# A change to a kernel

A Trainium2 kernel in Tile. Each change is traced through the code before it is run; then its result is given, and at the end why.

## The inputs

From the reference program:

~~~python
D_MODEL = 2048
BATCH = 1
SEQ = 256
DEPTH = 4
N_MIXERS = 3
RMS_EPS = 1e-6
RWKV_HEAD_DIM = 64
RWKV_HEADS = D_MODEL // RWKV_HEAD_DIM
DECAY_LORA = 96
AAA_LORA = 96
MV_LORA = 64
RWKV_LN_EPS = 64e-5
ATT_HEAD_DIM = 128
DILATED_CONFIG = ((128, 1), (512, 4), (2048, 16))
ATT_GROUPS = len(DILATED_CONFIG)
ATT_HEADS_PER_GROUP = D_MODEL // (2 * ATT_HEAD_DIM)
ATT_BRANCH = ATT_HEADS_PER_GROUP * ATT_HEAD_DIM
ATT_QKV = 3 * ATT_GROUPS * ATT_BRANCH
ATT_BLOCK = 128
ROPE_THETA = 500000.0
ROPE_DIM = ATT_HEAD_DIM // 4
POOL_WINDOWS = (2, 4, 8, 16)
POOL_WIDTH = D_MODEL
POOL_GROUP = POOL_WIDTH // len(POOL_WINDOWS)
DEPTH_2 = 2
EPS = 1e-6
GRID_W = 64
HEAD_DIM = 128
ATTN_HEADS = D_MODEL // 256
KV_HEADS = max(1, ATTN_HEADS // 4)
ATTN_WIDTH = ATTN_HEADS * HEAD_DIM
KV_WIDTH = KV_HEADS * HEAD_DIM
Q_BLOCK = 128
ROPE_THETA_2 = 10000.0
ROPE_HALF = HEAD_DIM // 2
LRU_WIDTH = D_MODEL // 2
LRU_BLOCKS = 8
LRU_BLOCK = LRU_WIDTH // LRU_BLOCKS
LRU_C = 8.0
CONV_W = 4
def setup_inputs(seed=0):
    out = dict(first_inputs(seed))
    for name, value in second_inputs(seed + 1).items():
        if name != "x":
            out[name + "_2"] = value
    return out
def setup_inputs(seed=0):
    import zlib
    import numpy as np
    out = dict(_drawn_inputs(seed))
    spreads = {}
    factors = {'a_w1': 8.0,
     'a_w2': 8.0,
     'a_lnx_b': 3.488,
     'a_v0': 21.453,
     'b_qn_w': 6.572,
     'b_kn_w': 6.23,
     'q_norm_gain_2': 8.0,
     'k_norm_gain_2': 8.0,
     'lru_ba_2': 5.103,
     'lru_bx_2': 2.967,
     'a_v1': 8.0,
     'a_v2': 7.338}
    for name, (base, spread) in spreads.items():
        noise = np.random.default_rng([zlib.crc32(name.encode()), seed]).standard_normal(out[name].shape)
        drawn = base * np.exp(spread * noise) if base else spread * noise
        out[name] = __import__('jax').numpy.asarray(drawn.astype(out[name].dtype))
    for name, factor in factors.items():
        out[name] = (out[name] * factor).astype(out[name].dtype)
    return out
~~~

## The kernel

This version passes the check below. Parts that the changes do not touch are left out, as marked.

~~~python
import math
from contextlib import ExitStack, contextmanager
import numpy as np
import concourse.bass as bass
import concourse.bacc as bacc
import concourse.tile as tile
from concourse import mybir
from concourse.bass_utils import run_bass_kernel_spmd
F32 = mybir.dt.float32
FR = mybir.dt.float32r
I32 = mybir.dt.int32
AF = mybir.ActivationFunctionType
OP = mybir.AluOpType
AX = mybir.AxisListType
PSUM = bass.MemoryType.PSUM
DRAM = bass.MemoryType.DRAM
T = 256
# ... lines 18 to 24 stand in the diff
    ("lru_bx_2", 2, 8), ("lru_lambda_2", 2, 8),
]
VOFF = {}
_o = 0
for _n, _r, _t in VEC_SPEC:
    VOFF[_n] = _o
    _o += _r * _t
NVEC = _o
def make_consts():
    parts = {}
    p = np.arange(128)
    s = p % 64
    parts["ident"] = np.eye(128)
    t = np.arange(64)
# ... lines 39 to 47 stand in the diff
    parts["reset"] = np.broadcast_to((np.arange(256) % 64 != 0)[None], (128, 256))
    parts["inv"] = np.broadcast_to((500000.0 ** (-np.arange(0, 32, 2) / 32)).astype(np.float32)[None], (128, 16))
    cnt = np.minimum(np.arange(16)[None] + 1, np.array([2, 4, 8, 16])[:, None])
    parts["rcnt"] = np.broadcast_to((1.0 / cnt).reshape(1, 64), (128, 64))
    off, o, arrs = {}, 0, []
    for k, v in parts.items():
        v = np.asarray(v, np.float32)
        off[k] = (o, v.shape[1])
        o += v.shape[1]
        arrs.append(v)
    return np.ascontiguousarray(np.concatenate(arrs, 1)), off
CONSTS, COFF = make_consts()
def make_tables():
    p, t = np.arange(128)[:, None], np.arange(128)[None]
    masks = []
    for dil in (1, 4, 16):
        row = []
        for tt, ss in ((0, 0), (1, 0), (1, 1)):
            d = (p + 128 * tt) - (t + 128 * ss)
            row.append(np.where((d >= 0) & (d <= 128 * dil) & (d % dil == 0), 0.0, -1e30))
        masks.append(np.concatenate(row, 1))
    f = np.where(p <= t, 0.0, 1e30)
    b = np.where(p >= t, 0.0, 1e30)
    odd = np.concatenate([f, 0 * f, 0 * f, b], 1)
    tok = np.arange(256)
    inv = (10000.0 ** (-np.arange(0, 64, 2) / 64)).astype(np.float32)
    ang = np.concatenate([(tok // 64).astype(np.float32)[:, None] * inv, (tok % 64).astype(np.float32)[:, None] * inv], 1)
    ax = np.stack([np.cos(ang.astype(np.float64)), np.sin(ang.astype(np.float64))], 1).reshape(2, 128, 128)
    ax = ax.transpose(1, 0, 2).reshape(128, 256)
    f32 = lambda z: np.ascontiguousarray(z, np.float32)
    return {"t_mask": f32(np.stack(masks)), "t_odd": f32(odd), "t_axial": f32(ax)}
# ... lines 79 to 81 left out
BANKS = {True: {"ps": 3, "tp": 1, "bt": 1, "gm": 2, "gy": 1}, False: {"ps": 4, "tp": 2, "gm": 2}}
# ... lines 83 to 88 left out
class Builder:
    def __init__(self, tc, ctx, I, out):
        self.tc, self.nc, self.ctx, self.I, self.out = tc, tc.nc, ctx, I, out
        e = ctx.enter_context
        self.pools, self.lpools, self.lctx = {}, {}, ctx
# ... lines 94 to 101 left out
        self.ident = self.c("ident")
# ... lines 103 to 109 left out
    def layer(self):
        with ExitStack() as st:
# ... lines 112 to 114 left out
    def spawn(self, gen, after=0.0):
# ... lines 116 to 127 left out
    def pump(self, us):
        self.now += us
        end = self.now
        while self.tasks and min(a[0] for a in self.tasks) <= end:
            self._run()
    def urgent(self, gen):
        while True:
# ... lines 135 to 139 left out
    def drain(self, cond=None):
        while self.tasks and not (cond and cond()):
            self._run()
        assert cond is None or cond()
    def pe(self, us):
        self.now += us
    def c(self, n):
        o, w = COFF[n]
        return self.cst[:, o:o + w]
# ... lines 149 to 151 left out
    def t(self, tag, shape, dt=F32, bufs=2):
        if tag in KEPT:
            assert bufs in (2, KEPT[tag]), tag
            return self.pools[tag].tile(shape, dt, name=tag)
        if tag not in self.lpools:
            self.lpools[tag] = self.lctx.enter_context(
                self.tc.tile_pool(name="p_" + tag, bufs=bufs, reuse_waits="tile"))
        return self.lpools[tag].tile(shape, dt, name=tag)
# ... lines 160 to 166 left out
    def tp(self):
        return self.p("tp", (128, 2, 256))
    def gm(self, shape=(128, 512)):
        return self.p("gm", shape)
    def split(self, hi, lo, src, eng=None):
        self.nc.scalar.copy(hi, src)
        (eng or self.nc.vector).tensor_tensor(lo, src, hi.bitcast(F32), OP.subtract)
    def weights(self, src, shape):
        raw = self.t("wr", shape, F32, 4)
        self.nc.sync.dma_start(raw, src)
        self.wcount += 1
# ... lines 178 to 184 stand in the diff
    def proj(self, w, col0, n, acts, consume, chunks=None, after=None):
        nc = self.nc
        chunks = list(range(len(acts))) if chunks is None else list(chunks)
        pts = [self.p("ps") for _ in range(2)]
        for c in chunks:
            self.drain(lambda: acts[c] is not None)
            ah, al = acts[c]
            for j in range(2):
                r0 = c * 512 + j * 256
                wh, wl = self.weights(w[r0:r0 + 256, col0:col0 + n].rearrange("(k p) n -> p k n", p=128), [128, 2, n])
                for k in range(2):
                    kk = j * 2 + k
                    st = c == chunks[0] and kk == 0
                    sp = c == chunks[-1] and kk == 3
                    for t in range(2):
                        o = pts[t][:, :n]
                        sl = slice(t * 128, t * 128 + 128)
# ... lines 202 to 210 left out
    def to_fm(self, src, nft, consume):
        nc = self.nc
        for fp in range(nft // 2):
            q = self.tp()
            for f in range(2):
                for t in range(2):
                    nc.tensor.transpose(q[:, f, t * 128:t * 128 + 128],
                                        src[:, t, (fp * 2 + f) * 128:(fp * 2 + f) * 128 + 128], self.ident)
# ... lines 219 to 221 left out
    def acts_from(self, src, box, c, scale=None):
        nc = self.nc
        hi, lo = self.act_pair()
        def consume(fp, q):
            if scale is None:
                self.split(hi[:, fp * 2:fp * 2 + 2], lo[:, fp * 2:fp * 2 + 2], q)
                return
            for f in range(2):
                ft = fp * 2 + f
                nc.scalar.activation(hi[:, ft], q[:, f], AF.Copy, scale=scale(ft))
                nc.vector.scalar_tensor_tensor(lo[:, ft], q[:, f], scale(ft), hi[:, ft].bitcast(F32),
                                               OP.mult, OP.subtract)
        yield from self.to_fm(src, 4, consume)
        box[c] = (hi, lo)
# ... lines 236 to 256 left out
    def row_rstd(self, eps=1e-6):
        nc = self.nc
        v = self.t("rs_v", [128, 2], F32, 2)
        nc.vector.tensor_reduce(v, self.ssq, AX.X, OP.add)
# ... lines 261 to 272 left out
        nc, I = self.nc, self.I
# ... lines 274 to 301 left out
    def w_out(self, w, outs, chunks, last=True):
        nc = self.nc
        self.uid += 1
        store = not last or self.following in (0, 1, 2, 3, 4, 5)
        xd = [self.dram.tile([256, 512], F32, name="xd%d_%d" % (self.uid, g)) for g in range(4)] if store else None
        if last:
            self.nxt = State()
        free = 4 - len(outs)
        for g in range(4):
            if last:
                xt = self.t("q4", [128, 2, 512], F32, 8)
                self.x[g] = xt
                xt = [xt[:, 0], xt[:, 1]]
            else:
                xt = [self.t("st", [128, 512], F32, 2) for _ in range(2)]
            for t in range(2):
                nc.sync.dma_start(xt[t], self.xd[g][t * 128:t * 128 + 128, :])
            def add(pts, xt=xt, g=g):
                for t in range(2):
                    nc.vector.tensor_tensor(xt[t], pts[t], xt[t], OP.add)
                    if store:
                        nc.sync.dma_start(xd[g][t * 128:t * 128 + 128, :], xt[t])
                if last:
                    self.row_ssq(g)
            hook = {}
            if last and g == 3:
                for i in range(3):
                    if i - free in chunks:
                        hook[i - free] = self.prep(self.nxt, i)
                    else:
                        self.spawn(self.prep(self.nxt, i))
            self.proj(w, g * 512, 512, outs, add, chunks, hook)
        if last:
            self.spawn(self.prep(self.nxt, 3), 1.0)
            if self.following in (6, None):
                self.drain()
        self.xd = xd
    def finish(self, st, g, li):
# ... lines 340 to 346 left out
        nc.gpsimd.tensor_tensor(o, o, gn.unsqueeze(1).to_broadcast([128, 2, 512]), OP.mult)
        yield 1.0
        if g == 3:
            rstd, _ = self.row_rstd()
            for i in range(4):
                for t in range(2):
                    if i % 2 == t:
                        nc.scalar.activation(self.x[i][:, t], self.x[i][:, t], AF.Copy, scale=rstd[:, t:t + 1])
# ... lines 355 to 357 left out
    def prep_rwkv(self, st, g, li):
        nc = self.nc
        hc = self.t("q4", [128, 4, 256], F32, 8)
        def consume(fp, q):
            for f in range(2):
                ft = fp * 2 + f
                nc.scalar.activation(hc[:, ft], q[:, f], AF.Copy, scale=self.v("norm_w", li, 16, g * 4 + ft))
# ... lines 365 to 368 left out
        while any(h is None for h in st.h):
# ... lines 370 to 372 left out
        for t in range(2):
            nc.vector.tensor_scalar(dg[:, t], self.ident, st.rstd[:, t:t + 1], None, op0=OP.mult)
# ... lines 375 to 379 left out
        nc.scalar.copy(rb, q[:, 0])
        for c in range(4):
            hc = st.h[c]
            nc.vector.tensor_tensor(hc, hc, rb.unsqueeze(1).to_broadcast([128, 4, 256]), OP.mult)
            xc = self.t("q4", [128, 4, 256], F32, 8)
            eng = nc.gpsimd if c else nc.vector
            eng.tensor_tensor(xc[:, :, 1:256], hc[:, :, 0:255], hc[:, :, 1:256], OP.subtract)
            eng.tensor_scalar(xc[:, :, 0:1], hc[:, :, 0:1], -1.0, None, op0=OP.mult)
            st.xx[c] = xc
    def rwkv(self, ia, li):
        nc, I = self.nc, self.I
        st = self.nxt
        self.banks = BANKS[True]
        def mixed(m, j, c, a, slow=False):
            for f in range(2):
                ft = a * 2 + f
                mu = self.v("a_mu", ia * 6 + j, 16, c * 4 + ft)
                if slow:
                    nc.scalar.activation(m[:, f], st.xx[c][:, ft], AF.Copy, scale=mu)
# ... lines 399 to 402 left out
        def mix(j, box, c):
            while st.xx[c] is None:
                yield 0.5
            hi, lo = self.act_pair()
            for a in range(2):
                m = self.t("e2", [128, 2, 256], F32, 7)
                mixed(m, j, c, a)
                self.split(hi[:, a * 2:a * 2 + 2], lo[:, a * 2:a * 2 + 2], m)
            box[c] = (hi, lo)
        mg = self.dram.tile([128, 16, 256], F32, name="mg%d" % ia)
# ... lines 413 to 419 left out
        def take_g(box, c):
            hi, lo = self.act_pair()
            for a in range(2):
                m = self.t("st", [128, 2, 256], F32, 2)
                nc.sync.dma_start(m, mg[:, c * 4 + a * 2:c * 4 + a * 2 + 2])
                self.split(hi[:, a * 2:a * 2 + 2], lo[:, a * 2:a * 2 + 2], m)
            box[c] = (hi, lo)
            yield 0.0
        def lora_w(w1, n):
            w1 = w1.rearrange("(k p) n -> p k n", p=128)
            ws = []
            for a in range(2):
                raw = self.t("wr", [128, 8, n], F32, 4)
                nc.sync.dma_start(raw, w1[:, a * 8:a * 8 + 8])
                hi, lo = self.t("z", [128, 8, n], FR, 4), self.t("z", [128, 8, n], FR, 4)
                self.split(hi, lo, raw)
                ws.append((hi, lo))
# ... lines 437 to 445 left out
        def lora_fin(q, n, tag, func):
# ... lines 447 to 449 left out
            hid[tag] = hd
        hid = {}
        def lora(j, w1, n, tag, func):
            ws = lora_w(w1, n)
            q = self.gm()[0:n, 0:256]
            for c in range(4):
                hl = self.t("GM", [128, 2, 4, 256], FR, 2)
                for a in range(2):
                    m = self.t("e2", [128, 2, 256], F32, 7)
                    mixed(m, j, c, a, True)
                    s = slice(a * 2, a * 2 + 2)
                    nc.scalar.copy(hl[:, 0, s], m)
# ... lines 462 to 465 left out
        def lora_v(box):
            ws = lora_w(I["a_v1"][ia - 1], 64)
            q = self.gm()[0:64, 0:256]
            for c in range(4):
                while box[c] is None:
                    yield 1.0
                lora_mm(q, ws, c, *box[c])
                yield 2.0
            lora_fin(q, 64, "hv", AF.Copy)
        def spill(dst):
            def consume(pts):
                for t in range(2):
                    s = self.t("st", [128, 512], F32, 2)
                    nc.scalar.copy(s, pts[t])
                    nc.sync.dma_start(dst[t * 128:t * 128 + 128, :], s)
            return consume
        scr = {}
        for nm in "krv":
# ... lines 484 to 490 stand in the diff
        for nm, j in (("k", 1), ("r", 0), ("v", 2)):
            nbox = [None] * 4
            for g in range(4):
                hook = {}
                if g == 3:
                    for c in range(4):
                        hook[c] = take_g(nbox, c) if nm == "v" else mix({"k": 0, "r": 2}[nm], nbox, c)
                if nm == "r" and g == 3 and ia > 0:
                    self.drain(lambda: "ha" in hid)
                    self.spawn(lora_v(nbox))
                self.proj(I["a_w_in"][ia, j], g * 512, 512, box, spill(scr[nm][g]), None, hook)
                if nm == "k" and g == 0:
                    self.spawn(lora(4, I["a_w1"][ia], 96, "hw", AF.Tanh))
                if nm == "k" and g == 3:
                    self.spawn(lora(5, I["a_a1"][ia], 96, "ha", AF.Copy))
                if nm == "r" and g == 1:
# ... lines 507 to 516 stand in the diff
                    self.lo_share = 2
                if nm == "v":
                    S["g"][g] = True
            box = nbox
        outs = [None] * 4
        for g in range(4):
            def gate(pts, g=g):
                if S["z"][g] is None:
                    S["z"][g] = self.t("z", [128, 2, 512], F32, 4)
                zt = S["z"][g]
                for hb in range(2):
                    cs = slice(hb * 256, hb * 256 + 256)
                    if not S["done"][g * 2 + hb]:
                        for t in range(2):
                            nc.scalar.activation(zt[:, t, cs], pts[t][:, cs], AF.Tanh, scale=0.5)
                            nc.vector.scalar_tensor_tensor(zt[:, t, cs], zt[:, t, cs], 1.0, pts[t][:, cs], OP.add, OP.mult)
                        continue
                    th = self.t("st", [128, 2, 256], F32, 2)
                    for t in range(2):
                        nc.scalar.activation(th[:, t], pts[t][:, cs], AF.Tanh, scale=0.5)
                        nc.vector.scalar_tensor_tensor(th[:, t], th[:, t], 1.0, pts[t][:, cs], OP.add, OP.mult)
                    nc.vector.tensor_tensor(zt[:, :, cs], zt[:, :, cs], th, OP.mult)
                S["gate"][g] = True
            self.proj(I["a_w_in"][ia, 3], g * 512, 512, box, gate)
        def acts(c):
            while not (S["done"][2 * c] and S["done"][2 * c + 1]):
                yield 1.0
            yield from self.acts_from(S["z"][c], outs, c)
# ... lines 545 to 552 stand in the diff
        for b in range(8):
            while not S["g"][b // 2] or "hv" not in S["hid"] or (b > 0 and not S["ops"][b - 1]):
                yield 1.0
            self.spawn(self.urgent(self.rwkv_block(ia, b)))
            yield PERIOD
    def rwkv_block(self, ia, b):
        nc, I, S = self.nc, self.I, self.S
        scr, hw, ha, hv = S["scr"], S["hid"]["hw"], S["hid"]["ha"], S["hid"]["hv"]
        g, o = b // 2, (b % 2) * 256
        c0 = b * 256
        B2 = [128, 2, 256]
        def load(t, src):
            nc.sync.dma_start(t, src[g][:, o:o + 256].rearrange("(t p) n -> p t n", p=128))
# ... lines 566 to 568 left out
        def lora2(w2, n):
            wt = self.t("lw", [n + 1, 256], F32, 2 - (ia > 0))
            nc.sync.dma_start(wt, w2[:, c0:c0 + 256])
            return wt
        kt = load(self.t("ld", B2, F32, 2), scr["k"])
        kkb = self.bcast(I["a_rows"][ia, b, 0:256], "kkb", 256, 1)
        w2 = lora2(I["a_w2x"][ia], 96)
        a2 = lora2(I["a_a2x"][ia], 96)
        vt = load(self.t("vt", B2, F32, 3), scr["v"])
        if ia > 0:
            v2 = lora2(I["a_v2x"][ia - 1], 64)
            vf = load(tmp(), self.vfirst)
        rt = load(self.t("ld", B2, F32, 2), scr["r"])
        yield 4.0
        kk = self.t("kk", B2, F32, 1)
        nc.vector.tensor_tensor(kk, kt, kkb.unsqueeze(1).to_broadcast([128, 2, 256]), OP.mult)
# ... lines 585 to 587 left out
        nc.vector.tensor_reduce(ss, sq.rearrange("p t (h n) -> p (t h) n", n=64), AX.X, OP.add)
        nc.vector.tensor_scalar(ss, ss, 1e-24, None, op0=OP.max)
        inv = self.rsqrt(ss, 8, "rk")
        kk3 = kk.rearrange("p t (h n) -> p (t h) n", n=64)
        nc.gpsimd.tensor_tensor(kk3, kk3, inv.unsqueeze(2).to_broadcast([128, 8, 64]), OP.mult)
        def lora_out(wt, hid):
            q = self.p("bt", (128, 2, 256))
            for f in range(2):
                nc.tensor.matmul(q[:, f], wt[:, f * 128:f * 128 + 128], hid, start=True, stop=True)
            self.pe(0.9)
            s = tmp()
            nc.scalar.activation(s, q, AF.Tanh, scale=0.5)
            nc.scalar.activation(s, s, AF.Copy, scale=0.5, bias=0.5)
# ... lines 601 to 604 left out
        if ia > 0:
# ... lines 606 to 611 left out
            nc.scalar.activation(th, q, AF.Tanh, scale=0.5)
# ... lines 613 to 621 left out
        nc.vector.tensor_tensor(dd[:, :, 1:65], cum3, mid.to_broadcast([128, 8, 64]), OP.subtract)
        nc.vector.tensor_scalar(dd[:, :, 0:1], mid, -1.0, None, op0=OP.mult)
        ep = self.t("e2", [128, 8, 66], F32, 7)
        nc.scalar.activation(ep[:, :, 0:65], dd[:, :, 0:65], AF.Exp, scale=-C0)
        en = self.t("e2", [128, 8, 64], F32, 7)
        nc.scalar.activation(en, dd[:, :, 1:65], AF.Exp, scale=C0)
        em = self.t("em", [128, 8], F32, 2)
        nc.scalar.activation(em, mid.rearrange("p c a -> p (c a)"), AF.Exp, scale=-C0)
# ... lines 630 to 632 left out
        nc.gpsimd.tensor_tensor(fdb[:, :, 0:3], fd.rearrange("p (f c) -> p f c", c=4)[:, :, 0:3].unsqueeze(3).to_broadcast([128, 2, 3, 2]),
                                self.c("half").unsqueeze(1).unsqueeze(1).to_broadcast([128, 2, 3, 2]), OP.mult)
        yield 6.0
        while b > 1 and not S["chunks"][b - 2]:
# ... lines 637 to 646 left out
        def e4(tl, lo):
            return tl.rearrange("p (q a) n -> p q a n", a=2)[:, :, :, lo:lo + 64]
        def fm(src):
            q = self.p("bt", (128, 2, 256))
            for f in range(2):
                for t in range(2):
                    nc.tensor.transpose(q[:, f, t * 128:t * 128 + 128], src[:, t, f * 128:f * 128 + 128], self.ident)
# ... lines 654 to 657 left out
        for f in range(2):
            ka = b * 2 + f
            nc.scalar.activation(kf[:, f], av[:, f], AF.Identity, scale=self.v("a_k_a", ia, 16, ka),
                                 bias=self.omka[:, ia * 16 + ka:ia * 16 + ka + 1])
# ... lines 662 to 675 left out
        S["ops"][b] = True
        rkc = self.t("rkc", [128, 2, 2], F32, 2)
        nc.gpsimd.tensor_tensor(rkc, self.c("half").unsqueeze(1).to_broadcast([128, 2, 2]),
                                self.vec[:, VOFF["a_r_k"] + ia * 16 + b * 2:VOFF["a_r_k"] + ia * 16 + b * 2 + 2]
                                .unsqueeze(2).to_broadcast([128, 2, 2]), OP.mult)
        yield 3.0
        qb = self.gm()
# ... lines 683 to 688 left out
        nc.scalar.copy(bon, qb[:, 0:8])
        GM = self.t("GM", [128, 4, 4, 128], F32, 2)
        gmask = self.c("gmask").unsqueeze(1).to_broadcast([128, 2, 256])
        for hh in range(4):
            f, hp = hh // 2, hh % 2
            pr_ = slice(hp * 64, hp * 64 + 64)
            q = self.gm((128, 4, 128))
# ... lines 696 to 702 left out
        UV = self.t("q4", [128, 2, 2, 256], F32, 8)
        for par in range(2):
            rs = slice(par * 64, par * 64 + 64)
            nc.scalar.copy(UV[rs, :, par, :], vt[rs])
        vt3 = vt.rearrange("p t (h n) -> p (t h) n", n=64)
        nc.gpsimd.tensor_tensor(vt3, vt3, bon.unsqueeze(2).to_broadcast([128, 8, 64]), OP.mult)
        BT = self.t("q4", [128, 6, 128], F32, 8)
        for f in range(2):
            q = self.gm((128, 4, 128))
            for c in range(3):
                nc.tensor.transpose(q[:, c], BK[:, f, c], self.ident)
# ... lines 714 to 780 stand in the diff
            yield 1.0
        yield 1.0
        rows = self.bcast(I["a_rows"][ia, b, 256:768], "rows", 512, 1)
        lnw, lnb = rows[:, 0:256], rows[:, 256:512]
        yt = self.t("yt", B2, F32, 2)
        st = None
        for c in range(4):
            pq, par = c // 2, c % 2
            ar = slice(64, 128) if par == 0 else slice(0, 64)
            kr = slice(0, 64) if par == 0 else slice(64, 128)
            to = 0 if par == 0 else 64
            gy = self.p("gy", (128, 6, 64))
            for hh in range(4):
                nc.tensor.matmul(gy[:, hh], GM[kr, hh, c], UV[kr, pq, par, hh * 64:hh * 64 + 64],
# ... lines 795 to 800 left out
            nc.scalar.copy(G[ar], gy[ar, 0:4])
            yield 0.5
            for hh in range(4):
                nc.tensor.matmul(gy[ar, hh], X[ar, hh * 2 + pq], G[ar, hh], start=False, stop=(hh == 3), skip_group_check=True)
            self.pe(0.5)
            nc.scalar.copy(UV[ar, pq, par].rearrange("p (h n) -> p h n", n=64), gy[ar, 0:4])
            yield 0.5
            if c < 3:
                for hh in range(4):
                    f, hp = hh // 2, hh % 2
                    nc.tensor.matmul(gy[hp * 64:hp * 64 + 64, 4 + f], BT[:, f * 3 + c, hp * 64:hp * 64 + 64],
                                     UV[:, pq, par, hh * 64:hh * 64 + 64], start=False, stop=True, skip_group_check=True)
                self.pe(0.5)
                if st is None:
                    st = self.t("S", [128, 2, 2, 64], F32, 1)
                fdc = fdb[:, :, c].unsqueeze(3).to_broadcast([128, 2, 2, 64])
                zb = gy[:, 4:6].unsqueeze(2).to_broadcast([128, 2, 2, 64])
# ... lines 818 to 822 left out
            for hh in range(4):
                nc.tensor.matmul(gy[kr, hh], GM[ar, hh, c, to:to + 64], UV[ar, pq, par, hh * 64:hh * 64 + 64],
                                 start=False, stop=(hh == 3), skip_group_check=True)
            self.pe(0.5)
            nc.scalar.copy(yt[kr, pq].rearrange("p (h n) -> p h n", n=64), gy[kr, 0:4])
            yield 0.7
        S["chunks"][b] = True
        y3 = yt.rearrange("p t (h n) -> p (t h) n", n=64)
        mean = self.t("gn_m", [128, 8], F32, 2)
        nc.vector.tensor_reduce(mean, y3, AX.X, OP.add)
        nc.vector.tensor_scalar(mean, mean, 1.0 / 64, None, op0=OP.mult)
        nc.gpsimd.tensor_tensor(y3, y3, mean.unsqueeze(2).to_broadcast([128, 8, 64]), OP.subtract)
# ... lines 835 to 838 left out
        nc.vector.tensor_reduce(var, sq.rearrange("p t (h n) -> p (t h) n", n=64), AX.X, OP.add)
        nc.vector.tensor_scalar(var, var, 1.0 / 64, 64e-5, op0=OP.mult, op1=OP.add)
        rv = self.rsqrt(var, 8, "rg")
        nc.vector.tensor_tensor(y3, y3, rv.unsqueeze(2).to_broadcast([128, 8, 64]), OP.mult)
        nc.gpsimd.tensor_tensor(yt, yt, lnw.unsqueeze(1).to_broadcast([128, 2, 256]), OP.mult)
        nc.gpsimd.tensor_tensor(yt, yt, lnb.unsqueeze(1).to_broadcast([128, 2, 256]), OP.add)
        nc.gpsimd.tensor_tensor(yt, yt, vt, OP.add)
        yield 4.0
        if S["z"][g] is None:
            S["z"][g] = self.t("z", [128, 2, 512], F32, 4)
        z = S["z"][g][:, :, o:o + 256]
        if S["gate"][g]:
# ... lines 851 to 853 left out
        S["done"][b] = True
    def evac(self, dst, pts, c0, n, rstd):
        for t in range(2):
            self.nc.scalar.activation(dst[:, t], pts[t][:, c0:c0 + n], AF.Copy, scale=rstd[:, t:t + 1])
    def silu_part(self, pts, hr, dst):
        nc = self.nc
        for t in range(2):
            nc.scalar.activation(dst[:, t], pts[t], AF.Tanh, scale=hr[:, t:t + 1])
# ... lines 862 to 876 left out
    def log_sigmoid(self, x, shape, tag):
# ... lines 878 to 880 left out
        nc.scalar.activation(e, e, AF.Exp, scale=-1.0)
# ... lines 882 to 884 left out
    def qk_fm(self, e, nh, gain, rope, dst, box, key):
# ... lines 886 to 889 left out
        nc.vector.tensor_reduce(ms, sq.rearrange("p t (h n) -> p (t h) n", n=128), AX.X, OP.add)
        nc.vector.tensor_scalar(ms, ms, 1.0 / 128, 1e-6, op0=OP.mult, op1=OP.add)
        inv = self.rsqrt(ms, 2 * nh, "rk")
        e3 = e.rearrange("p t (h n) -> p (t h) n", n=128)
        nc.gpsimd.tensor_tensor(e3, e3, gain.unsqueeze(1).to_broadcast([128, 2 * nh, 128]), OP.mult)
        nc.vector.tensor_tensor(e3, e3, inv.unsqueeze(2).to_broadcast([128, 2 * nh, 128]), OP.mult)
        rope(e, nh)
        yield 9.0
        def consume(fp, q):
            nc.scalar.copy(dst[:, fp * 2:fp * 2 + 2], q)
        yield from self.to_fm(e, nh, consume)
        box[key] = True
    def rope_tables(self):
        nc, I = self.nc, self.I
# ... lines 904 to 908 left out
        nc.vector.tensor_tensor(ang, pf.unsqueeze(2).to_broadcast([128, 2, 16]),
                                self.c("inv").unsqueeze(1).to_broadcast([128, 2, 16]), OP.mult)
# ... lines 911 to 914 left out
        for bits in (9, 9, 10, 24):
            c = float(np.float32(rest))
# ... lines 917 to 929 left out
    def dilated(self):
        nc, I = self.nc, self.I
# ... lines 932 to 995 left out
        def combine(O, ml, flags):
# ... lines 997 to 1012 left out
            for gi in range(3):
                eng = nc.vector if gi == 2 else nc.gpsimd
# ... lines 1015 to 1049 left out
        outs = [None] * 2
# ... lines 1051 to 1062 left out
        for u in range(2):
            def gate(pts, u=u):
# ... lines 1065 to 1072 left out
    def pool(self):
        nc, I = self.nc, self.I
# ... lines 1075 to 1079 left out
        def windows(j, u):
# ... lines 1081 to 1084 left out
            for k in range(j + 1):
                d = 1 << k
                s2 = self.t("q4", [128, 4, 256], F32, 8)
                eng = nc.vector if k % 2 == 0 else nc.gpsimd
# ... lines 1089 to 1096 left out
            hi, lo = self.t("dh", [128, 4, 256], FR, 2), self.t("dl", [128, 4, 256], FR, 2)
            self.split(hi, lo, s)
            diffs[j][0] = (hi, lo)
        def group(j):
            y = self.t("z", [128, 2, 512], F32, 4)
            scale = self.bcast(I["c_scale"][0, j * 512:j * 512 + 512], "rows", 512, 2)
# ... lines 1103 to 1107 left out
        outs = [None] * 4
# ... lines 1109 to 1128 left out
        for j in range(4):
            def gate(pts, j=j):
# ... lines 1131 to 1139 left out
    def even(self):
        nc, I = self.nc, self.I
# ... lines 1142 to 1163 left out
        lo = VOFF["lru_lambda_2"]
# ... lines 1165 to 1305 left out
        outs = [None] * 4
# ... lines 1307 to 1318 left out
        def tail_y(g, sl):
# ... lines 1320 to 1323 left out
            hi, lo = self.act_pair()
# ... lines 1325 to 1330 left out
        def gate(tail, g):
# ... lines 1332 to 1342 left out
    def odd(self):
        nc, I = self.nc, self.I
# ... lines 1345 to 1352 left out
        on = self.t("od_o", [128, 1], F32, 1)
        nc.gpsimd.memset(on, 1.0)
        one = self.t("od_1", [8, 256], F32, 1)
        nc.gpsimd.memset(one, 1.0)
        def gates():
# ... lines 1358 to 1360 left out
            raw = self.t("th", [128, 16, 32], F32, 4)
# ... lines 1362 to 1390 left out
            M = self.t("gr3", [8, 2, 256], F32, 1)
# ... lines 1392 to 1408 left out
            nc.scalar.activation(cl, q[:, 1], AF.Exp, scale=-1.0)
# ... lines 1410 to 1412 left out
        def fm(key, e, dst, scale):
            def put(fp, q):
                nc.scalar.activation(dst[:, fp * 2:fp * 2 + 2], q, AF.Copy, scale=scale)
# ... lines 1416 to 1418 left out
        def heads(u, v2, qT, kT, vt):
            while not (("q", u) in ready and ("k", u) in ready and "cl" in G):
# ... lines 1421 to 1423 left out
            for a in range(2):
                hh = v2 * 2 + a
                h = u * 4 + hh
                mb = self.t("mb", [128, 2, 256], F32, 2)
                src = md[h]
                nc.sync.dma_start(mb, bass.AP(tensor=src.tensor, offset=src.offset, ap=[[0, 128], [256, 2], [1, 256]]))
                yield 3.0
                s_ = self.gm((128, 2, 256))
# ... lines 1432 to 1436 left out
                for (d, s, o0, o1, t0) in ((0, 0, 0, 256, 0), (1, 1, 256, 512, 0), (1, 0, 512, 640, 0), (0, 1, 640, 768, 128)):
                    n = o1 - o0
                    mk = msk[:, d] if n == 256 else (msk[:, 0, 0:128] if d == 0 else msk[:, 1, 128:256])
                    nc.vector.scalar_tensor_tensor(Df[:, o0:o1], mb[:, d, t0:t0 + n], gc[:, d, s, h:h + 1], mk,
                                                   OP.subtract, OP.max)
                nc.scalar.activation(Df, Df, AF.Exp, scale=-1.0)
# ... lines 1443 to 1458 left out
                for d in range(2):
                    qn = self.gm((128, 2, 256))
# ... lines 1461 to 1466 left out
                    for t in range(2):
                        dst = ht[:, t, a * 256:a * 256 + 256]
                        if d == 0:
                            nc.scalar.activation(dst, qn[:, t], AF.Copy, scale=rd[:, 0, t:t + 1])
# ... lines 1471 to 1490 left out
        outs = [None] * 4
# ... lines 1492 to 1495 left out
        def norm(g, ths):
            while hs[g] is None:
# ... lines 1498 to 1504 left out
            nc.vector.tensor_reduce(ms, sq.rearrange("p t (h n) -> p (t h) n", n=256), AX.X, OP.add)
            nc.vector.tensor_scalar(ms, ms, 0.25 / 256, 1e-6, op0=OP.mult, op1=OP.add)
            inv = self.rsqrt(ms, 4, "rk")
            nc.vector.tensor_scalar(inv, inv, 0.5, None, op0=OP.mult)
            h3 = ht.rearrange("p t (h n) -> p (t h) n", n=256)
            gn = self.bcast(I["odd_norm_gain_2"][0, g * 512:g * 512 + 512], "rows", 512, 2)
            nc.gpsimd.tensor_tensor(ht, ht, gn.unsqueeze(1).to_broadcast([128, 2, 512]), OP.mult)
            nc.vector.tensor_tensor(h3, h3, inv.unsqueeze(2).to_broadcast([128, 4, 256]), OP.mult)
        def tail(g, sl):
# ... lines 1514 to 1517 left out
            while len(started) <= g:
                yield 1.0
            yield from self.acts_from(ht, outs, g)
        for g in range(4):
            def oget(pts, g=g):
                ths = []
                for t in range(2):
                    th = self.t("th", [128, 512], F32, 4)
                    nc.scalar.activation(th, pts[t], AF.Tanh, scale=st.hr[:, t:t + 1])
# ... lines 1527 to 1536 left out
        self.w_out(I["odd_w_out_2"][0], outs, range(4))
INS = ["positions", "a_w_in", "a_w1", "a_a1", "a_v1", "a_w_out", "b_w_in", "b_qn_w", "b_kn_w", "b_w_out",
       "c_w_in", "c_w_grp", "c_scale", "c_w_out", "final_gain_2", "even_w_in_2", "even_w_out_2", "q_norm_gain_2",
       "k_norm_gain_2", "lru_wa_2", "lru_wx_2", "odd_w_in_2", "odd_gate_bias_2", "odd_norm_gain_2", "odd_w_out_2"]
def host_inputs(inputs):
    a = {n: np.ascontiguousarray(inputs[n]) for n in INS}
    a["x"] = np.ascontiguousarray(np.asarray(inputs["x"])[0])
    rows = [np.asarray(inputs[n]).reshape(r * t, 128) for n, r, t in VEC_SPEC]
    a["vecs"] = np.ascontiguousarray(np.concatenate(rows, 0).T)
    a["consts"] = CONSTS
    a.update(TABLES)
    for n, w, bias in (("a_w2x", "a_w2", "a_w0"), ("a_a2x", "a_a2", "a_a0"), ("a_v2x", "a_v2", "a_v0")):
        a[n] = np.ascontiguousarray(np.concatenate([np.asarray(inputs[w]), np.asarray(inputs[bias])[:, None]], 1))
    rows = [np.asarray(inputs[n]).reshape(2, 8, 1, 256) for n in ("a_k_k", "a_lnx_w", "a_lnx_b")]
# ... lines 1551 to 1557 stand in the diff
            order.append(None)
        b.load_x(I["x"], order[0])
        if "vf_dbg" in I:
            b.vfirst = [I["vf_dbg"][:, g * 512:g * 512 + 512] for g in range(4)]
        for li, nxt in zip(order, order[1:]):
            b.following = nxt
            with b.layer():
                if li in (0, 3):
                    b.rwkv(li // 3, li)
                elif li == 1:
                    b.dilated()
# ... lines 1569 to 1572 left out
                elif li == 5:
                    b.odd()
        b.drain()
def kernel(**inputs):
    arrays = host_inputs(inputs)
    nc = bacc.Bacc("TRN2", target_bir_lowering=False, num_devices=1)
    I = {n: nc.dram_tensor(n, v.shape, mybir.dt.from_np(v.dtype), kind="ExternalInput").ap() for n, v in arrays.items()}
# ... lines 1580 to 1584 left out
~~~

## The check

Each version is built for the chip and then run in the instruction-level simulator with its race detector on. The run must end, and the outputs must be finite and agree with the reference within bounds. A version can fail by a data race, a semaphore race, a deadlock, NaN or inf, wrong values, a read of memory that it has not written, or a refusal by the build. The simulator fills memory that was never written with NaN and refuses most reads of bytes that still belong to an earlier tile. Tile gives a tile its slot at its first write; tiles of one tag take their slots in the order in which the code first writes them, while other ready work may be reordered; a deadlock over slots is found when the kernel is built. The race detector takes semaphore waits and drains, with what follows from them, as order. Queue order serves between TensorE's matmuls and transposes, except in the row-tile case below; on another engine it does not order a compute instruction's write after an earlier compute instruction's read, whatever the distance. It also counts as data races, when nothing orders them, two engines on one PSUM bank and 32-partition quadrant, reads included; two matmuls from different row tiles of one tiling mode into one bank and quadrant; and two Pool instructions in which different Q7 cores both read or both write the same 16 partitions, the cores being counted from each operand's start partition. A wait on an engine's compute instruction covers its earlier compute instructions. Most reads of SBUF or PSUM bytes last written under another tensor's name are refused, padding included.

## Change 1, to the kernel above

~~~diff
--- before.py
+++ after.py
@@ -18,7 +18,7 @@
 D = 2048
 PRIO = 100000
 C0 = math.exp(-0.5)
-PERIOD = 50.0
+PERIOD = 40.0
 VEC_SPEC = [
     ("norm_w", 4, 16), ("norm_gain_2", 2, 16), ("a_mu", 12, 16), ("a_r_k", 2, 16),
     ("a_k_a", 2, 16), ("conv_w_2", 4, 8), ("conv_b_2", 1, 8), ("lru_ba_2", 2, 8),
@@ -39,9 +39,12 @@
     le = (t[None] >= s[:, None])
     lt = (t[None] > s[:, None])
     parts["gmask"] = np.concatenate([le, lt, lt, le], 1)
-    parts["bd32"] = (s[:, None] // 32 == t[None] // 32)
-    parts["off32"] = (s[:, None] // 32 != t[None] // 32)
-    parts["i32"] = (p[:, None] % 32 == np.arange(32)[None])
+    b16, b32 = s[:, None] // 16 == t[None] // 16, s[:, None] // 32 == t[None] // 32
+    parts["bd16"] = b16
+    parts["off16"] = b32 & ~b16
+    parts["off32"] = ~b32
+    parts["i16"] = (p[:, None] % 16 == np.arange(16)[None])
+    parts["odd16"] = (p[:, None] // 16 % 2 == np.arange(2)[None])
     parts["i64"] = (s[:, None] == t[None])
     parts["ones"] = np.ones((128, 128))
     parts["half"] = (p[:, None] // 64 == np.arange(2)[None])
@@ -178,7 +181,8 @@
         eng = self.nc.gpsimd if self.lo_share and self.wcount % self.lo_share == 0 else None
         hi = self.t("wh", shape, FR, 3)
         lo = self.t("wl", shape, FR, 3)
-        self.split(hi, lo, raw, eng)
+        for k in range(2):
+            self.split(hi[:, k], lo[:, k], raw[:, k], eng)
         return hi, lo
     def act_pair(self):
         return self.t("ah", [128, 4, 256], FR, 4), self.t("al", [128, 4, 256], FR, 4)
@@ -484,7 +488,7 @@
             scr[nm] = [self.dram.tile([256, 512], F32, name="%s%d_%d" % (nm, ia, g)) for g in range(4)]
         if ia == 0:
             self.vfirst = scr["v"]
-        S = self.S = {"scr": scr, "hid": hid, "done": [False] * 8, "gate": [False] * 4, "chunks": [False] * 8, "inv": [False] * 8, "ops": [False] * 8, "z": [None] * 4, "g": [None] * 4}
+        S = self.S = {"scr": scr, "hid": hid, "done": [False] * 8, "gate": [False] * 4, "chunks": [False] * 8, "inv": [False] * 8, "rec": [False] * 8, "ops": [False] * 8, "z": [None] * 4, "g": [None] * 4}
         box = [None] * 4
         for c in range(4):
             self.spawn(mix(1, box, c))
@@ -507,10 +511,6 @@
                     self.spawn(keep_g())
                 if nm == "v" and g == 0:
                     self.drain(lambda: "ha" in hid and "hw" in hid)
-                    self.abd = self.t("abd", [128, 8, 128], F32, 1)
-                    self.ybd = self.t("ybd", [128, 8, 128], F32, 1)
-                    nc.gpsimd.memset(self.abd, 0.0)
-                    nc.gpsimd.memset(self.ybd, 0.0)
                     if ia == 0:
                         hid["hv"] = None
                     self.spawn(self.rwkv_blocks(ia))
@@ -545,8 +545,9 @@
         for c in range(4):
             self.spawn(acts(c))
         self.w_out(I["a_w_out"][ia], outs, (0, 1), False)
+        self.w_out(I["a_w_out"][ia], outs, (2,), False)
         self.lo_share = 0
-        self.w_out(I["a_w_out"][ia], outs, (2, 3))
+        self.w_out(I["a_w_out"][ia], outs, (3,))
         self.banks = BANKS[False]
     def rwkv_blocks(self, ia):
         S = self.S
@@ -714,67 +715,75 @@
             self.pe(0.32)
             nc.scalar.copy(BT[:, f * 3:f * 3 + 3], q[:, 0:3])
         yield 1.0
-        while b > 0 and not S["inv"][b - 1]:
+        while b > 0 and not S["rec"][b - 1]:
             yield 1.0
-        A, Y = self.abd, self.ybd
         GM2 = GM.rearrange("p h (q a) n -> p (h q) a n", a=2)
-        X = self.t("X", [128, 8, 64], F32, 2)
-        W = self.t("W", [128, 8, 64], F32, 1)
-        M = W
-        nc.scalar.copy(M[0:64], GM2[0:64, :, 1, 0:64])
-        nc.scalar.copy(M[64:128], GM2[64:128, :, 0, 64:128])
-        Mc = self.t("Mc", [128, 8, 32], F32, 1)
+        Md = self.t("Md", [128, 8, 32], F32, 1)
         for i in range(4):
             rs = slice(i * 32, i * 32 + 32)
-            nc.scalar.copy(Mc[rs], GM2[rs, :, 1 - i // 2, rs])
-        Xc = self.t("Xc", [128, 8, 32], F32, 1)
-        nc.scalar.copy(Xc, self.c("i32").unsqueeze(1).to_broadcast([128, 8, 32]))
+            nc.scalar.copy(Md[rs], GM2[rs, :, 1 - i // 2, rs])
+        Mc = self.t("Mc", [128, 8, 16], F32, 1)
+        odd = self.c("odd16")
+        nc.scalar.activation(Mc, Md[:, :, 0:16], AF.Copy, scale=odd[:, 0:1])
+        nc.vector.scalar_tensor_tensor(Mc, Md[:, :, 16:32], odd[:, 1:2], Mc, OP.mult, OP.add)
+        Xc = self.t("Xc", [128, 8, 16], F32, 1)
+        nc.scalar.copy(Xc, self.c("i16").unsqueeze(1).to_broadcast([128, 8, 16]))
         yield 1.0
-        for hf in range(2):
-            q = self.gm((128, 4, 128))
-            for u4 in range(4):
-                u = hf * 4 + u4
-                nc.tensor.transpose(q[0:64, u4], M[:, u], self.ident)
-            self.pe(0.43)
+        def shuffled(r):
+            mb = self.t("mb", [128, 8, 16], F32, 2)
+            nc.vector.stream_shuffle(mb[:, :, 0:15 - r], Mc[:, :, r + 1:16], [r] * 16 + [r + 16] * 16)
+            return mb
+        nb = shuffled(0)
+        for r in range(15):
+            n, mb = 15 - r, nb
+            nc.vector.tensor_tensor(mb[:, :, 0:n], mb[:, :, 0:n], Xc[:, :, r:r + 1].to_broadcast([128, 8, n]), OP.mult)
+            if r < 14:
+                nb = shuffled(r + 1)
+            nc.vector.tensor_tensor(Xc[:, :, r + 1:16], Xc[:, :, r + 1:16], mb[:, :, 0:n], OP.add)
+            if r % 4 == 3:
+                yield 1.6
+        S["rec"][b] = True
+        while b > 0 and not S["inv"][b - 1]:
+            yield 0.5
+        X = self.t("X", [128, 8, 64], F32, 2)
+        def flipped(tag, src):
+            d = self.t(tag, [128, 8, 64], F32, 1)
+            for hf in range(2):
+                us = slice(hf * 4, hf * 4 + 4)
+                q = self.gm((128, 4, 128))
+                for u4 in range(4):
+                    src(q[0:64, u4], hf * 4 + u4)
+                self.pe(0.43)
+                for par in range(2):
+                    rs = slice(par * 64, par * 64 + 64)
+                    nc.scalar.copy(d[rs, us], q[0:64, :, rs])
+            return d
+        def flip_m(o, u):
             for par in range(2):
                 rs = slice(par * 64, par * 64 + 64)
-                nc.scalar.copy(A[rs, hf * 4:hf * 4 + 4, rs], q[0:64, :, rs])
-        def shuffled(r):
-            mb = self.t("mb", [128, 8, 32], F32, 2)
-            nc.vector.stream_shuffle(mb[:, :, 0:31 - r], Mc[:, :, r + 1:32], [r] * 32)
-            return mb
-        nb = shuffled(0)
-        for r in range(31):
-            n, mb = 31 - r, nb
-            nc.vector.tensor_tensor(mb[:, :, 0:n], mb[:, :, 0:n], Xc[:, :, r:r + 1].to_broadcast([128, 8, n]), OP.mult)
-            if r < 30:
-                nb = shuffled(r + 1)
-            nc.vector.tensor_tensor(Xc[:, :, r + 1:32], Xc[:, :, r + 1:32], mb[:, :, 0:n], OP.add)
-            if r % 4 == 3:
-                yield 2.2
-        nc.vector.tensor_tensor(X.rearrange("p u (i c) -> p u i c", c=32), Xc.unsqueeze(2).to_broadcast([128, 8, 2, 32]),
-                                self.c("bd32").rearrange("p (i c) -> p i c", c=32).unsqueeze(1).to_broadcast([128, 8, 2, 32]),
+                nc.tensor.transpose(o[:, rs], GM2[rs, u, 1 - par, rs], self.ident[rs, rs])
+        def product(L, R):
+            q = self.gm((128, 8, 64))
+            for u in range(8):
+                for par in range(2):
+                    rs = slice(par * 64, par * 64 + 64)
+                    nc.tensor.matmul(q[rs, u], L[rs, u], R[rs, u], start=True, stop=True)
+            self.pe(1.7)
+            return q
+        A = flipped("A", flip_m)
+        nc.vector.tensor_tensor(X.rearrange("p u (i c) -> p u i c", c=16), Xc.unsqueeze(2).to_broadcast([128, 8, 4, 16]),
+                                self.c("bd16").rearrange("p (i c) -> p i c", c=16).unsqueeze(1).to_broadcast([128, 8, 4, 16]),
                                 OP.mult)
         yield 0.8
-        for hf in range(2):
-            q = self.gm((128, 4, 128))
-            for u4 in range(4):
-                nc.tensor.transpose(q[0:64, u4], X[:, hf * 4 + u4], self.ident)
-            self.pe(0.43)
-            for par in range(2):
-                rs = slice(par * 64, par * 64 + 64)
-                nc.scalar.copy(Y[rs, hf * 4:hf * 4 + 4, rs], q[0:64, :, rs])
-        q1 = self.gm((128, 8, 64))
-        for u in range(8):
-            nc.tensor.matmul(q1[:, u], A[:, u], X[:, u], start=True, stop=True)
-        self.pe(1.7)
-        nc.vector.tensor_tensor(W, q1, self.c("off32").unsqueeze(1).to_broadcast([128, 8, 64]), OP.mult)
-        yield 1.2
-        q2 = self.gm((128, 8, 64))
-        for u in range(8):
-            nc.tensor.matmul(q2[:, u], Y[:, u], W[:, u], start=True, stop=True)
-        self.pe(1.7)
-        nc.vector.tensor_tensor(X, q2, X, OP.add)
+        for off in ("off16", "off32"):
+            q1 = product(A, X)
+            W = self.t("W", [128, 8, 64], F32, 1)
+            nc.vector.tensor_tensor(W, q1, self.c(off).unsqueeze(1).to_broadcast([128, 8, 64]), OP.mult)
+            Y = flipped("Y", lambda o, u: nc.tensor.transpose(o, X[:, u], self.ident))
+            yield 1.2
+            q2 = product(Y, W)
+            nc.vector.tensor_tensor(X, q2, X, OP.add)
+            yield 0.8
         nc.vector.tensor_tensor(X, X, self.c("i64").unsqueeze(1).to_broadcast([128, 8, 64]), OP.subtract)
         S["inv"][b] = True
         while b > 0 and not S["chunks"][b - 1]:
@@ -1551,7 +1560,7 @@
     a["a_rows"] = np.ascontiguousarray(np.concatenate(rows, 2).reshape(2, 8, 768))
     return a
 def build(nc, I, out, layers=(0, 1, 2, 3, 4, 5, 6)):
-    with tile.TileContext(nc) as tc, ExitStack() as ctx:
+    with tile.TileContext(nc, schedule_with_timeline_sim=True) as tc, ExitStack() as ctx:
         b = Builder(tc, ctx, I, out)
         order = list(layers)
         if order[-1] != 6:
~~~

### Trace

**1. Hunks in order.**
- `PERIOD` goes from 50.0 to 40.0: spacing of block generators.
- Constants: `bd32` and `i32` go; `bd16`, `off16`, `i16`, `odd16` come; `off32` stays.
- `weights`: the split of tile `raw` is done per k half, into tags `wh`, `wl`.
- `S` gains `"rec"`.
- `abd`, `ybd` and their memsets go.
- `w_out` over (2, 3) becomes (2,) and then (3,).
- Block inverse: tags `Md`, `Mc`, `Xc`, `mb`, `A`, `Y`, `W`, `X`; PSUM tag `gm` (2 banks); 15 shuffle steps in place of 31; half-array matmuls and transposes.
- `schedule_with_timeline_sim=True` on the context.

**2. Constants.** With `t = np.arange(64)`, `bd16`, `off16` and `off32` are (128, 64); `i16` is (128, 16); `odd16` is (128, 2). The change is 64+64+16+2 − (64+32) = +50 columns, or 200 bytes per partition. `b32 & ~b16` acts on bool arrays, so `~` is a logical not. Do the names removed still have readers? The printed uses of `c("bd32")` and `c("i32")` are both in the removed lines. In space, `abd` and `ybd` free 4096 bytes each, while `A` and `Y` take 2048 each and `Md` 1024; `Mc`, `Xc` and `mb` shrink. The total falls.

**3. Weights split.** Each call in the printed code that passes through `proj` has shape `[128, 2, n]`, so k = 0, 1 covers the whole tile. Both halves of `hi` are written by ScalarE before the subtraction reads them, and Tile tracks the tile. Nothing is left unwritten.

**4. `w_out` in three passes.** The first non-last pass gives `xd`, the second reads it through `self.xd[g]` and stores a new one, the third reads that. `uid` keeps the DRAM names distinct. In the last pass `free = 4 - len(outs)` = 0, and `i - free in chunks` asks whether 0, 1 or 2 lies in (3,). None does, so all three preps are spawned at g = 3, after `self.x[0..2]` were set and their adds traced. Prep 3 is spawned after the loop. The sum over chunks 0 to 3 is complete.

**5. The recurrence.** `Md` takes 32 rows at a time: i = 0 reads `GM2[0:32, :, 1, 0:32]`, i = 3 reads `GM2[96:128, :, 0, 96:128]`. `Mc` multiplies columns 0:16 by `odd[:, 0:1]`, which is 1 where p//16 is even, then adds columns 16:32 by `odd[:, 1:2]`. That selects each 16-row diagonal block. For r = 0 the mask is sixteen 0s and sixteen 16s, giving 15 columns; r = 7 gives 8; r = 14 gives one column from `Mc[:, :, 15:16]` with rows 14 and 30. The mask has 32 entries and all are below 32. `shuffled(r + 1)` reads `Mc`, not `Xc`, so running it early is harmless. Every column of `mb` read was written.

**6. Slots.** `Xc` has one slot and `rec[b]` is set before the read of `Xc` that builds `X`. Could block b+1 name a new `Xc` while block b waits at `inv[b - 1]`? The order of the generators depends on `spawn` and `urgent`, partly left out. With a spacing of 40 the previous inverse has a wide lead, and the new tile's write only awaits a release that does not depend on block b+1. No cycle is shown by the printed lines. `W` and `Y` are taken twice per block with one slot; the first `q2 = product(Y, W)` is traced before the second `W`, so their releases come in order.

**7. `product`.** For par 0, L and R sit on partitions 0:64 and the output on 0:64; for par 1 all sit on 64:128. These are array tiles (0, 0) and (64, 64). They share a bank: `gm` of (128, 8, 64) is 8·64·4 = 2048 bytes. Do they share a quadrant? The row tile at 0 writes quadrants 0 and 1, the one at 64 writes quadrants 2 and 3. Each matmul has `start=True, stop=True` and nothing is accumulated, so clearing the written bits over the bank loses nothing. By the Trainium skill's PSUM page, access to different quadrants of one bank is permitted at once. This pair is clean.

**8. `flip_m`.** The lines are `rs = slice(par * 64, par * 64 + 64)` and `nc.tensor.transpose(o[:, rs], GM2[rs, u, 1 - par, rs], self.ident[rs, rs])`, with `o` being `q[0:64, u4]`.
- u4 = 0, par 0: input and identity on partitions 0:64, so row tile 0; output `q[0:64, 0, 0:64]`.
- u4 = 0, par 1: input and identity on partitions 64:128, so row tile 64; output `q[0:64, 0, 64:128]`.
- u4 = 3, par 1: row tile 64; output `q[0:64, 3, 64:128]`.

`q` is one `gm` tile of (128, 4, 128), 2048 bytes, exactly one bank. Unlike in step 7, the partitions written are 0:64 for both parities: quadrants 0 and 1 of the same bank, from row tiles 0 and 64 of one 64-row mode. The columns differ, but that does not separate them: the Trainium skill's PSUM page says different row tiles may not access the same bank at the same time, and reports that two such writes into one bank and quadrant raise the collision error.

Does something order them? Between the eight transposes there is only the loop itself; `self.pe(0.43)` adds to a clock, and the ScalarE copies come after all eight. Queue order does not serve across row tiles under the stated check. Nor does Tile help: its bank tracker leaves two TensorE instructions to queue order and excepts row tiles. The old code transposed `M[:, u]` over all 128 partitions, so it had one row tile only. The two transposes are adjacent and unordered in every block, 0 included.

**9. Other transposes and numbers.** `Y` uses `X[:, u]` over 128 partitions with the full identity: one row tile. `A` holds M transposed per half, so `product(A, X)` is M·X and `product(Y, W)` is X·W. The two levels, `off16` then `off32`, extend 16 to 32 to 64. Operand bases match within each product. The values agree with the old inverse.

**10. Scheduler flag.** The lines that interpret `schedule_with_timeline_sim` are not printed; nothing shown makes it a refusal, and no reordering can supply a wait between the transposes.

**11. Weighing.** The finding of step 8 is independent of schedule: row tiles 0 and 64 write quadrants 0 and 1 of one bank with no wait. The slot question of step 6 and the flag are only possible. The forecast is a data race reported on the `flip_m` transposes in the first block.

Verdict before the run: it fails with a data race (chance of passing: 7 in 100).

### Result

The version failed with a data race.

~~~text
PsumBankConflict: PSUM bank conflict (core 0): PE WRITE(qgm_2735) and the earlier PE WRITE(qgm_2735) both use PSUM bank 6, partitions 0-31, and nothing orders them: the earlier instruction is PE instruction #1092 and engine PE is only synchronized with PE instructions through #1072. PSUM collision: two Tensor Engine matmuls from different row tiles (stationary operands at SBUF partitions 0 and 64, tiling mode 64x128) write the same PSUM bank quadrant (partitions 0-63 and 0-63) without ordering. The PE array runs different row tiles of one tiling mode concurrently; on trn2 this is NRT error 1004 (PSUM_COLLISION) at 4 or more fp32 columns per matmul and silently wrong sums at 1-2 columns.
Prior Instruction I-2736 :  PE Matmult wait:S[Activation_49]>=322 out=[dt.float32@qgm_2735_set:[[512, 64], [1, 64]]] in=[dt.float32@cst_108_set:[[1124, 64], [1, 64]], dt.float32@GM_2523_set+128:[[2048, 64], [1, 64]]] start_tensor_calc=True stop_tensor_calc=True is_transpose=True tile_size=(64, 64) tile_position=(0, 0) 
Current Instruction I-2737 :  PE Matmult out=[dt.float32@qgm_2735_set+64:[[512, 64], [1, 64]]] in=[dt.float32@cst_108_set+72000:[[1124, 64], [1, 64]], dt.float32@GM_2523_set+131136:[[2048, 64], [1, 64]]] start_tensor_calc=True stop_tensor_calc=True is_transpose=True tile_size=(64, 64) tile_position=(64, 0) 
~~~

## Trying a fix

Step 8 already found it: I-2736 and I-2737 are the par 0 and par 1 transposes of `flip_m`, row tiles 0 and 64, both writing partitions 0-63 of `qgm_2735`, bank 6. The repair must give each row tile its own output quadrants, as `product` does.

~~~diff
--- before.py
+++ after.py
@@ -749,18 +749,12 @@
         def flipped(tag, src):
             d = self.t(tag, [128, 8, 64], F32, 1)
-            for hf in range(2):
-                us = slice(hf * 4, hf * 4 + 4)
-                q = self.gm((128, 4, 128))
-                for u4 in range(4):
-                    src(q[0:64, u4], hf * 4 + u4)
-                self.pe(0.43)
+            q = self.gm((128, 8, 64))
+            for u in range(8):
                 for par in range(2):
                     rs = slice(par * 64, par * 64 + 64)
-                    nc.scalar.copy(d[rs, us], q[0:64, :, rs])
+                    nc.tensor.transpose(q[rs, u], src(u, par, rs), self.ident[rs, rs])
+            self.pe(0.86)
+            nc.scalar.copy(d, q)
             return d
-        def flip_m(o, u):
-            for par in range(2):
-                rs = slice(par * 64, par * 64 + 64)
-                nc.tensor.transpose(o[:, rs], GM2[rs, u, 1 - par, rs], self.ident[rs, rs])
         def product(L, R):
             q = self.gm((128, 8, 64))
@@ -771,5 +765,5 @@
             self.pe(1.7)
             return q
-        A = flipped("A", flip_m)
+        A = flipped("A", lambda u, par, rs: GM2[rs, u, 1 - par, rs])
         nc.vector.tensor_tensor(X.rearrange("p u (i c) -> p u i c", c=16), Xc.unsqueeze(2).to_broadcast([128, 8, 4, 16]),
                                 self.c("bd16").rearrange("p (i c) -> p i c", c=16).unsqueeze(1).to_broadcast([128, 8, 4, 16]),
@@ -780,5 +774,5 @@
             W = self.t("W", [128, 8, 64], F32, 1)
             nc.vector.tensor_tensor(W, q1, self.c(off).unsqueeze(1).to_broadcast([128, 8, 64]), OP.mult)
-            Y = flipped("Y", lambda o, u: nc.tensor.transpose(o, X[:, u], self.ident))
+            Y = flipped("Y", lambda u, par, rs: X[rs, u])
             yield 1.2
             q2 = product(Y, W)
~~~

Row tile 0 now writes quadrants 0 and 1 only, row tile 64 quadrants 2 and 3, for both `A` and `Y`. The (128, 8, 64) tile is 2048 bytes, one bank, fully written before one ScalarE copy reads it, and the halves hold the same transposes. The `self.pe` total stays 0.86. Remaining risks are the column position 64 of a transpose, a fault in `product` that the first one hid, and slot order in later blocks. A pass is likely. Chance of passing: 80 in 100.

The patched version was refused by the build.

~~~text
DOES NOT COMPILE: (Matmult: I-2737)Source Kernel "kernel:"File "kernel.py",line 755 [INTERNAL_ERROR] [NCC_IBIR151] PSUM partition on transpose matrix multiplication outputs must be 0, got partition 64 instead!
[cut]
~~~

### A second try, on top of the first

The first try's cause stands, but its patch fell short: this is a build refusal, so the run says nothing of the race. I-2737 is the u = 0, par 1 transpose, `nc.tensor.transpose(q[rs, u], src(u, par, rs), self.ident[rs, rs])` with `rs` = 64:128, so its output starts at partition 64, and the message demands 0 for a transpose. The rest is cut. With outputs at partition 0, both 64-row tiles meet in quadrants 0 and 1 of one bank; moving the output is thus closed. What remains is one row tile: lay the two diagonal halves of `GM2` into one tile of 128 partitions and transpose that whole, as the old code did with `M` and the change did with `Y`. Tag `W` is free there. The `Y` transposes with output partition 64 carry the same slip and go back too.

~~~diff
--- before.py
+++ after.py
@@ -749,11 +749,13 @@
         def flipped(tag, src):
             d = self.t(tag, [128, 8, 64], F32, 1)
-            q = self.gm((128, 8, 64))
-            for u in range(8):
+            for hf in range(2):
+                us = slice(hf * 4, hf * 4 + 4)
+                q = self.gm((128, 4, 128))
+                for u4 in range(4):
+                    nc.tensor.transpose(q[0:64, u4], src[:, hf * 4 + u4], self.ident)
+                self.pe(0.43)
                 for par in range(2):
                     rs = slice(par * 64, par * 64 + 64)
-                    nc.tensor.transpose(q[rs, u], src(u, par, rs), self.ident[rs, rs])
-            self.pe(0.86)
-            nc.scalar.copy(d, q)
+                    nc.scalar.copy(d[rs, us], q[0:64, :, rs])
             return d
         def product(L, R):
@@ -765,5 +767,8 @@
             self.pe(1.7)
             return q
-        A = flipped("A", lambda u, par, rs: GM2[rs, u, 1 - par, rs])
+        M = self.t("W", [128, 8, 64], F32, 1)
+        nc.scalar.copy(M[0:64], GM2[0:64, :, 1, 0:64])
+        nc.scalar.copy(M[64:128], GM2[64:128, :, 0, 64:128])
+        A = flipped("A", M)
         nc.vector.tensor_tensor(X.rearrange("p u (i c) -> p u i c", c=16), Xc.unsqueeze(2).to_broadcast([128, 8, 4, 16]),
                                 self.c("bd16").rearrange("p (i c) -> p i c", c=16).unsqueeze(1).to_broadcast([128, 8, 4, 16]),
@@ -774,5 +779,5 @@
             W = self.t("W", [128, 8, 64], F32, 1)
             nc.vector.tensor_tensor(W, q1, self.c(off).unsqueeze(1).to_broadcast([128, 8, 64]), OP.mult)
-            Y = flipped("Y", lambda u, par, rs: X[rs, u])
+            Y = flipped("Y", X)
             yield 1.2
             q2 = product(Y, W)
~~~

Every transpose of `flipped` now reads 128 partitions, one row tile, and writes from partition 0, the form the passing kernel used, so both the refusal and the race should go. `M` takes the one slot of `W`, after block b - 1 has set `inv` and before this block's first `W`, whose write finds that slot free once the transposes of `M` have read it; space does not grow. The remaining risk is `product`, which pairs row tiles 0 and 64 in different quadrants, and whatever later blocks hide. Chance of passing: 84 in 100.

The patched version passed the check.

The pass confirms that the build takes these transposes and the check finds no fault; the patched version was not run on a chip. It cures the race: every transpose of `flipped` now reads all 128 partitions, so no two of them come from different row tiles. It gives up the half-array transposes of M and restores two ScalarE copies. "What remains is one row tile" is false, and so are "moving the output is thus closed" and the first try's "must give each row tile its own output quadrants": each row tile could write partitions 0:64 of its own `gm` tile, in a bank of its own. No other printed place needs mending.

## Why change 1 failed

The deciding rule stands in the race message, and the Trainium skill's PSUM page agrees: different row tiles may not access one bank at the same time, and software must order them. Queue order does not. Before the change, `M[:, u]` was transposed over all 128 partitions, one row tile per bank.

The first try met a second rule, which the build states: the output of a transpose must start at PSUM partition 0. So a half on row tile 64 cannot be sent to the quadrants from 64 up, although the matmuls of `product` may write there.

A chip would be harmed too: the page reports error 1004 at four or more fp32 columns, and here there are 64.

The trace in hindsight. Step 8 decided it and holds.

Step 6 rested on left-out lines, those of `spawn` and `urgent`, and step 10 on the unprinted handling of the scheduler flag. The patched version keeps the one-slot tags, with `W` now taken three times per block, the 15-step recurrence and the flag, so its pass settles those doubts for the check. It also keeps `product`, whose row tiles write different quadrants as step 7 says. The permission that step 7 cites is given for two engines, while the row-tile rule cited in step 8 names the whole bank, so the pass settles `product` for the check and not for a chip.

To carry over. A float32 transpose's output, as here, must start at PSUM partition 0, so its halves cannot be parted by quadrant.
